# A change to a kernel

A Trainium2 kernel in Tile for eight cores. Each change is traced through the code before it is run; then its result is given, and at the end why.

## The reference

~~~python
import math
import jax, jax.numpy as jnp
from jax import lax
import numpy as np
D_MODEL = 2048
BATCH = 1
SEQ = 1024
DEPTH = 1
CHUNK = 64
HEAD_DIM = 64
N_HEADS = 16
N_KV_HEADS = 2
GROUP = N_HEADS // N_KV_HEADS
ATTN_WIDTH = N_HEADS * HEAD_DIM
KV_WIDTH = N_KV_HEADS * HEAD_DIM
WINDOW = 128
WINDOW_CHUNKS = WINDOW // CHUNK
BAND = WINDOW_CHUNKS * CHUNK
N_BUCKETS = 32
MAX_DISTANCE = 128
CONV_WIDTH = D_MODEL // 2
CONV_K = 3
D_MIX = ATTN_WIDTH + CONV_WIDTH
SPLIT_SIZES = (ATTN_WIDTH, KV_WIDTH, KV_WIDTH, ATTN_WIDTH,
               CONV_WIDTH, CONV_WIDTH, CONV_WIDTH, CONV_WIDTH)
SPLIT_POINTS = tuple(int(s) for s in np.cumsum(SPLIT_SIZES)[:-1])
IN_COLS = int(sum(SPLIT_SIZES))
EPS = 1e-6
NEG = -1e30
kernel_name = "hymba_swa_sink_shortconv_t5bias"
def rmsnorm(x, w):
    xf = x.astype(jnp.float32)
    y = xf * lax.rsqrt(jnp.mean(xf * xf, axis=-1, keepdims=True) + EPS)
    return (y * w.astype(jnp.float32)).astype(x.dtype)
def t5_bucket(rel):
    n = -rel
    half = N_BUCKETS // 2
    ret = (n < 0).astype(np.int32) * half
    n = np.abs(n)
    max_exact = half // 2
    nf = np.maximum(n, 1).astype(np.float32)
    large = max_exact + (np.log(nf / max_exact) / math.log(MAX_DISTANCE / max_exact)
                         * (half - max_exact)).astype(np.int32)
    large = np.minimum(large, half - 1)
    return ret + np.where(n < max_exact, n, large).astype(np.int32)
def band_bias(rel_bias):
    i = np.arange(CHUNK)[:, None]
    j = np.arange(BAND)[None, :]
    rel = j - (WINDOW_CHUNKS - 1) * CHUNK - i
    bucket = jnp.asarray(t5_bucket(rel))
    b = jnp.take(rel_bias.astype(jnp.float32), bucket, axis=0)
    return jnp.transpose(b, (2, 0, 1)).reshape(N_KV_HEADS, GROUP, CHUNK, BAND)
def make_band(t):
    parts = []
    for s in reversed(range(WINDOW_CHUNKS)):
        if s == 0:
            parts.append(t)
        else:
            pad = [(0, 0)] * t.ndim
            pad[1] = (s, 0)
            parts.append(jnp.pad(t, pad)[:, :-s])
    return jnp.concatenate(parts, axis=2)
def swa_sink_attention(q, k, v, sinks, rel_bias):
    b_, s_, _ = q.shape
    nc = s_ // CHUNK
    q = q.reshape(b_, nc, CHUNK, N_KV_HEADS, GROUP, HEAD_DIM)
    kb = make_band(k.reshape(b_, nc, CHUNK, N_KV_HEADS, HEAD_DIM))
    vb = make_band(v.reshape(b_, nc, CHUNK, N_KV_HEADS, HEAD_DIM))
    logits = jnp.einsum('bnqkgd,bnskd->bnkgqs', q, kb).astype(jnp.float32)
    logits = logits * (1.0 / math.sqrt(HEAD_DIM)) + band_bias(rel_bias)[None, None]
    key_back = (WINDOW_CHUNKS - 1) - jnp.arange(BAND) // CHUNK
    valid = jnp.arange(nc)[:, None] >= key_back[None, :]
    logits = jnp.where(valid[None, :, None, None, None, :], logits, NEG)
    sink = sinks.astype(jnp.float32).reshape(1, 1, N_KV_HEADS, GROUP, 1, 1)
    m = jnp.maximum(jnp.max(logits, axis=-1, keepdims=True), sink)
    p = jnp.exp(logits - m)
    denom = jnp.sum(p, axis=-1, keepdims=True) + jnp.exp(sink - m)
    p = (p / denom).astype(vb.dtype)
    o = jnp.einsum('bnkgqs,bnskd->bnqkgd', p, vb)
    return o.reshape(b_, s_, ATTN_WIDTH)
def short_gated_conv(h, c_gate, b_gate, conv_w, conv_b):
    u = c_gate * h
    up = jnp.pad(u, ((0, 0), (CONV_K - 1, 0), (0, 0)))
    s_ = u.shape[1]
    y = conv_b
    for t in range(CONV_K):
        y = y + conv_w[t] * up[:, t:t + s_]
    return b_gate * y
def setup_float32(seed: int = 0) -> dict:
    key = jax.random.key(0)
    ks = jax.random.split(key, 9)
    f32 = jnp.float32
    x = jax.random.normal(ks[0], (BATCH, SEQ, D_MODEL), f32)
    norm_w = 1.0 + 0.02 * jax.random.normal(ks[1], (DEPTH, D_MODEL), f32)
    w_in = jax.random.normal(ks[2], (DEPTH, D_MODEL, IN_COLS), f32) * D_MODEL ** -0.5
    sinks = jax.random.normal(ks[3], (DEPTH, N_HEADS), f32)
    conv_w = jax.random.normal(ks[4], (DEPTH, CONV_K, CONV_WIDTH), f32) * CONV_K ** -0.5
    conv_b = 0.01 * jax.random.normal(ks[5], (DEPTH, CONV_WIDTH), f32)
    w_out = jax.random.normal(ks[6], (DEPTH, D_MIX, D_MODEL), f32) * D_MIX ** -0.5
    rel_bias = 0.5 * jax.random.normal(ks[7], (N_BUCKETS, N_HEADS), f32)
    final_norm_w = 1.0 + 0.02 * jax.random.normal(ks[8], (D_MODEL,), f32)
    return {"x": x, "norm_w": norm_w, "w_in": w_in, "sinks": sinks,
            "conv_w": conv_w, "conv_b": conv_b, "w_out": w_out,
            "rel_bias": rel_bias, "final_norm_w": final_norm_w}
def reference_float32(x, norm_w, w_in, sinks, conv_w, conv_b, w_out, rel_bias, final_norm_w):
    for l in range(DEPTH):
        hn = rmsnorm(x, norm_w[l])
        proj = jnp.einsum('bsd,de->bse', hn, w_in[l])
        q, k, v, g_attn, h, c_gate, b_gate, g_conv = jnp.split(proj, SPLIT_POINTS, axis=-1)
        attn = swa_sink_attention(q, k, v, sinks[l], rel_bias)
        conv = short_gated_conv(h, c_gate, b_gate, conv_w[l], conv_b[l])
        mixed = jnp.concatenate([attn * jax.nn.silu(g_attn),
                                 conv * jax.nn.silu(g_conv)], axis=-1)
        x = x + jnp.einsum('bse,ed->bsd', mixed, w_out[l])
    return rmsnorm(x, final_norm_w)
_drawn_inputs = setup_float32
def setup_float32(seed=0):
    import zlib
    import numpy as np
    out = dict(_drawn_inputs(seed))
    spreads = {}
    factors = {'norm_w': 3.449, 'sinks': 64.0, 'conv_b': 61.587, 'final_norm_w': 8.186, 'rel_bias': 5.706}
    for name, (base, spread) in spreads.items():
        noise = np.random.default_rng([zlib.crc32(name.encode()), seed]).standard_normal(out[name].shape)
        drawn = base * np.exp(spread * noise) if base else spread * noise
        out[name] = __import__('jax').numpy.asarray(drawn.astype(out[name].dtype))
    for name, factor in factors.items():
        out[name] = (out[name] * factor).astype(out[name].dtype)
    return out
def setup_inputs():
    return {k: jnp.asarray(v).astype(jnp.bfloat16) for k, v in setup_float32(0).items()}
def reference(**inputs):
    out = reference_float32(**{k: v.astype(jnp.float32) for k, v in inputs.items()})
    return jax.tree.map(lambda v: v.astype(jnp.bfloat16), out)
~~~

## The kernel

This version passes the check below.

~~~python
import math
import numpy as np
import concourse.bass as bass
import concourse.tile as tile
from concourse import mybir
from concourse.masks import make_identity
from concourse.libnrt import PhysicalAddress, get_dma_mask_from_physical, logical_to_physical_core_id
from concourse.kernels.custom_comms.operand import DstId, remote_transfer
BF = mybir.dt.bfloat16
F32 = mybir.dt.float32
ALU = mybir.AluOpType
ACTF = mybir.ActivationFunctionType
AX = mybir.AxisListType
D = 2048
KT = 16
HALO = 64
TOK = 512
EPS = 1e-6
NEG8 = -8e30
def input_shard_spec():
    q = ("core_b", "hbm")
    return {
        "w_out": (None, None, q),
        "sinks": (None, q),
        "conv_w": (None, None, q),
        "conv_b": (None, q),
        "rel_bias": (None, q),
        "final_norm_w": (q,),
    }
def _onehot():
    rel = np.arange(192) - 127
    n = -rel
    half, me = 16, 8
    ret = (n < 0).astype(np.int32) * half
    n = np.abs(n)
    nf = np.maximum(n, 1).astype(np.float32)
    large = me + (np.log(nf / me) / math.log(128 / me) * (half - me)).astype(np.int32)
    large = np.minimum(large, half - 1)
    b = ret + np.where(n < me, n, large).astype(np.int32)
    e = np.zeros((32, 192), np.float32)
    e[b, np.arange(192)] = 8.0
    return e
HALF_GROUP = 4
ENGINES = 16
def _routes(parity):
    phys = [logical_to_physical_core_id(lg, parity, trn_type="TRN2") for lg in range(128)]
    table = {}
    for lg, ps in enumerate(phys):
        chip = lg - lg % 8
        rank = lg % 8
        first = chip + rank - rank % 4
        taken, group = 0, []
        for r in range(first, first + 4):
            pd = phys[r]
            free = get_dma_mask_from_physical(ps, pd) & ~taken
            eng = [e for e in range(ENGINES) if free >> e & 1][:4]
            assert len(eng) == 4
            m = sum(1 << e for e in eng)
            taken |= m
            group.append((pd, m))
        root = phys[chip]
        table[ps] = (rank, group, (root, get_dma_mask_from_physical(ps, root)))
    return table
def kernel(tc, ins, outs):
    nc = tc.nc
    x, w_in = ins["x"], ins["w_in"]
    out = outs[0]
    ET = mybir.EngineType
    routes = [_routes(0), _routes(1)]
    with (
        tc.sbuf_pool(name="sb", bufs=1) as sb,
        tc.sbuf_pool(name="wk", bufs=2) as wk,
        tc.psum_pool(name="ps", bufs=1) as ps,
        tc.tile_pool(name="dr", bufs=1, space=bass.MemoryType.DRAM) as dr,
        tc.manual_schedule(engines={ET.PE, ET.SP, ET.DVE, ET.Activation, ET.Pool}),
    ):
        warm = sb.tile([128, 512], BF, name="warm")
        nc.vector.memset(warm[:], 0.0)
        wps = ps.tile([128, 512], F32, tag="b7", name="wps")
        for _ in range(6):
            nc.tensor.matmul(wps[:], warm[:, 0:128], warm[:], start=True, stop=True)
        tabs = sb.tile([128, 2], F32, name="tabs")
        nc.vector.memset(tabs[:], 1.0)
        params = sb.tile([24, 128], BF, name="params")
        nc.scalar.dma_start(out=params[0:16, :], in_=ins["norm_w"][0].rearrange("(a b) -> a b", a=16))
        nc.scalar.dma_start(out=params[16:22, :], in_=ins["conv_w"][0].rearrange("t (a b) -> (t a) b", a=2))
        nc.scalar.dma_start(out=params[22:24, :], in_=ins["conv_b"][0].rearrange("(a b) -> a b", a=2))
        ident = sb.tile([128, 128], BF, name="ident")
        make_identity(nc, ident[:])
        pid_sp = nc.sync.partition_id()
        half_sp, cq_sp = pid_sp // 4, pid_sp % 4
        pid_g = nc.gpsimd.partition_id()
        cq_g = pid_g % 4
        pid_v = nc.vector.partition_id()
        half_v, cq_v = pid_v // 4, pid_v % 4
        xT = sb.tile([128, KT, HALO + TOK], BF, name="xT")
        Wkv = sb.tile([128, KT, 256], BF, tag="wA", name="Wkv")
        Wq = sb.tile([128, KT, 256], BF, tag="wB", name="Wq")
        Wg = sb.tile([128, KT, 2, 256], BF, tag="wC", name="Wg")
        Wc = sb.tile([128, KT, 3, 256], BF, name="Wc")
        wv = w_in[0].rearrange("(k p) c -> p k c", p=128)
        w5 = w_in[0][:, 1280:6400].rearrange("(k p) (s c) -> p k s c", p=128, s=5)
        csl = bass.ds(cq_sp * 256, 256)
        cslg = bass.ds(cq_g * 256, 256)
        ks = [(0, 1), (1, 2), (2, 4), (4, 8), (8, 12), (12, 16)]
        def load_x(k0, k1):
            nc.sync.dma_start_transpose(
                out=xT[:, k0:k1, HALO:], in_=x[0][bass.ds(half_sp * 512, 512), 128 * k0 : 128 * k1]
            )
        def load_kv(eng, k0, k1):
            eng.dma_start(out=Wkv[:, k0:k1, :], in_=wv[:, k0:k1, 1024:1280])
        load_kv(nc.scalar, 0, 2)
        nc.scalar.activation(tabs[:, 1:2], tabs[:, 0:1], ACTF.Silu)
        load_kv(nc.scalar, 2, 4)
        relb = sb.tile([32, 4], BF, name="relb")
        nc.scalar.dma_start(out=relb[:], in_=ins["rel_bias"][:, :])
        eh = nc.inline_tensor(_onehot(), name="t5_onehot")
        eh_sb = sb.tile([32, 192], F32, name="eh_sb")
        nc.scalar.dma_start(out=eh_sb[:], in_=eh[:, :])
        sink = sb.tile([128, 2], BF, name="sink")
        def load_g(eng, k0, k1, cs):
            if k1 - k0 == 1:
                eng.dma_start(out=Wg[:, k0, :, :], in_=w5[:, k0, 0:5:4, cs])
            else:
                for s in range(2):
                    eng.dma_start(out=Wg[:, k0:k1, s, :], in_=w5[:, k0:k1, 4 * s, cs])
        for k0, k1 in ks[:3]:
            load_g(nc.gpsimd, k0, k1, cslg)
        identf = sb.tile([128, 128], F32, name="identf")
        make_identity(nc, identf[:])
        for h in range(2):
            src = ins["sinks"][0].rearrange("(p h) -> h p", h=2)[h : h + 1, :]
            nc.gpsimd.dma_start(out=sink[64 * h : 64 * h + 64, :], in_=src.to_broadcast([64, 2]))
        ones = sb.tile([128, 2], F32, name="ones")
        nc.vector.memset(ones[:], 1.0)
        mhalf = sb.tile([128, 8], F32, name="mhalf")
        nc.vector.memset(mhalf[:], -0.5)
        epsb = sb.tile([128, 1], F32, name="epsb")
        nc.vector.memset(epsb[:], EPS)
        flags = sb.tile([128, 4], F32, name="flags")
        nc.vector.memset(flags[:, 0:1], 0.0)
        nc.vector.memset(flags[:, 1:2], 1.0)
        nc.vector.memset(flags[:, 2:3], NEG8)
        nc.vector.memset(flags[:, 3:4], 0.0)
        keep = sb.tile([128, 1], F32, name="keep")
        nc.vector.tensor_copy(keep[:], flags[:, bass.ds(half_v, 1)])
        negm = sb.tile([128, 1], F32, name="negm")
        nc.vector.tensor_copy(negm[:], flags[:, bass.ds(half_v + 2, 1)])
        pT_ps = ps.tile([128, 24], BF, tag="b7", name="pT_ps")
        nc.tensor.transpose(pT_ps[:], params[:], ident[0:24, 0:24])
        pT = sb.tile([128, 24], F32, name="pT")
        nc.vector.tensor_copy(pT[:], pT_ps[:])
        wps2 = ps.tile([128, 512], F32, tag="b6", name="wps2")
        for _ in range(2):
            nc.tensor.matmul(wps2[:], warm[:, 0:128], warm[:], start=True, stop=True)
        def load_group(k0, k1):
            load_x(k0, k1)
            nc.sync.dma_start(out=Wq[:, k0:k1, :], in_=wv[:, k0:k1, csl])
            if k0 >= 4:
                load_kv(nc.sync, k0, k1)
                load_g(nc.sync, k0, k1, csl)
        for k0, k1 in ks[:4]:
            load_group(k0, k1)
        relf = sb.tile([32, 4], F32, name="relf")
        t_sb = sb.tile([4, 192], BF, name="t_sb")
        xs0 = sb.tile([128, 2, HALO + TOK], BF, name="xs0")
        xs = [xs0[:, k] if k < 2 else xT[:, k] for k in range(KT)]
        acc = sb.tile([128, HALO + TOK], F32, name="acc")
        acc2 = sb.tile([128, TOK], F32, name="acc2")
        wkv = sb.tile([128, KT, 2, 64], BF, name="wkv")
        P1 = [ps.tile([128, TOK], F32, tag=f"b{i}", name=f"p1_{i}") for i in range(7)]
        def lhs1(i, k):
            if i == 0:
                return wkv[:, k, :, :].rearrange("p a b -> p (a b)")
            j = (i - 1) % 2
            if i < 3:
                return Wq[:, k, 128 * j : 128 * j + 128]
            return Wg[:, k, (i - 3) // 2, 128 * j : 128 * j + 128]
        def mm1(i, k):
            nc.tensor.matmul(P1[i][:], lhs1(i, k), xs[k][:, HALO:], start=(k == 0), stop=(k == KT - 1))
        sqs = {}
        def square(k):
            sq = wk.tile([128, TOK], F32, tag=f"w{k % 2}", name="sq")
            nc.scalar.activation(sq[:], xT[:, k, HALO:], ACTF.Square)
            sqs[k] = sq
        def scale(k):
            nc.vector.tensor_scalar(xs[k][:, HALO:], xT[:, k, HALO:], pT[:, k : k + 1], None, op0=ALU.mult)
        def accum(k):
            eng, a = (nc.vector, acc[:, HALO:]) if k % 2 == 0 else (nc.gpsimd, acc2[:])
            if k < 2:
                eng.tensor_copy(a, sqs[k][:])
            else:
                eng.tensor_add(a, a, sqs[k][:])
        def halo():
            sqh = sb.tile([128, KT, HALO], F32, name="sqh")
            nc.scalar.activation(sqh[:], xT[:, :, 0:HALO], ACTF.Square)
            nc.vector.tensor_tensor(
                xs0[:, :, 0:HALO], xT[:, 0:2, 0:HALO], pT[:, 0:2].unsqueeze(2).to_broadcast([128, 2, HALO]), op=ALU.mult
            )
            nc.vector.tensor_tensor(
                xT[:, 2:, 0:HALO], xT[:, 2:, 0:HALO], pT[:, 2:KT].unsqueeze(2).to_broadcast([128, KT - 2, HALO]), op=ALU.mult
            )
            nc.vector.tensor_reduce(acc[:, 0:HALO], sqh[:].rearrange("p k t -> p t k"), axis=AX.X, op=ALU.add)
        scr = dr.tile([4, 64, 192], BF, name="scr")
        bias = sb.tile([128, 2, 2, 128], BF, name="bias")
        def pick_kv(k0, k1):
            nc.vector.tensor_copy(
                wkv[:, k0:k1, :, :],
                Wkv[:, k0:k1, :].rearrange("p k (s h c) -> p k s h c", s=2, h=2)[:, :, :, bass.ds(cq_v // 2, 1), :].rearrange("p k s o c -> p k s (o c)"),
            )
        for k0, k1 in [(0, 2)] + ks[2:]:
            if k0 == 4:
                load_group(8, 12)
                nc.sync.dma_start_transpose(out=xT[:, :, 0:HALO], in_=x[0][bass.ds(half_sp * 448, 64), :])
                nc.sync.dma_start(out=scr[:], in_=t_sb[:].unsqueeze(1).to_broadcast([4, 64, 192]))
                load_group(12, 16)
                sf = scr[:].rearrange("h i u -> h (i u)")
                for p in range(2):
                    for h in range(2):
                        src = sf[2 * p + h : 2 * p + h + 1, 63 : 63 + 64 * 191].rearrange("o (i u) -> (o i) u", u=191)[:, 0:128]
                        nc.sync.dma_start(out=bias[64 * h : 64 * h + 64, 0, p, :], in_=src)
            if k0 == 12:
                halo()
            for k in range(k0, k1):
                square(k)
                scale(k)
                if k == k0:
                    pick_kv(k0, k1)
                if k >= 2:
                    accum(k - 2)
                if k < 12:
                    for i in (1, 2, 3, 4, 5, 6, 0):
                        mm1(i, k)
                if k == 3:
                    nc.vector.tensor_copy(relf[:], relb[:])
                    t_ps = ps.tile([4, 192], F32, tag="b7", name="t_ps")
                    nc.tensor.matmul(t_ps[:], relf[:], eh_sb[:], start=True, stop=True)
                    nc.vector.tensor_copy(t_sb[:], t_ps[:])
        accum(KT - 2)
        accum(KT - 1)
        nc.vector.tensor_add(acc[:, HALO:], acc[:, HALO:], acc2[:])
        def load_c(s, k0, k1):
            nc.sync.dma_start(out=Wc[:, k0:k1, s, :], in_=w5[:, k0:k1, 1 + s, csl])
        for s in range(3):
            for k0, k1 in ((0, 8), (8, 16)):
                load_c(s, k0, k1)
        wo = sb.tile([128, KT, 512], BF, name="wo")
        nc.sync.dma_start(out=wo[:], in_=ins["w_out"][0].rearrange("(k p) c -> p k c", p=128))
        xres = sb.tile([128, 4, 512], BF, name="xres")
        nc.sync.dma_start(
            out=xres[:],
            in_=x[0][bass.ds(half_sp * 512, 512), bass.ds(cq_sp * 512, 512)].rearrange("(t p) c -> p t c", p=128),
        )
        fw = sb.tile([128, 512], BF, name="fw")
        nc.sync.dma_start(out=fw[:], in_=ins["final_norm_w"].rearrange("(a b) -> a b", a=1).to_broadcast([128, 512]))
        for i in (0, 1):
            for k in range(12, KT):
                mm1(i, k)
        st = ps.tile([128, 8], F32, tag="b7", name="st")
        blk = [HALO, HALO + 128, HALO + 256, HALO + 384, 0]
        for j, b in enumerate(blk):
            nc.tensor.matmul(st[:, j : j + 1], acc[:, b : b + 128], ones[:, 0:1], start=True, stop=True, skip_group_check=True)
        r = sb.tile([128, 5], F32, name="r")
        nc.vector.tensor_scalar(r[:], st[:, 0:5], 1.0 / D, EPS, op0=ALU.mult, op1=ALU.add)
        nc.gpsimd.tensor_tensor(r[:], r[:], mhalf[:, 0:5], op=ALU.pow)
        bias0 = sb.tile([128, 2, 2, 128], BF, name="bias0")
        nc.vector.tensor_copy(bias[:, 1, :, :], bias[:, 0, :, :])
        nc.vector.tensor_copy(bias0[:], bias[:])
        nc.vector.tensor_scalar(bias0[:, 0, :, 0:64], bias[:, 0, :, 0:64], negm[:], None, op0=ALU.add)
        sinkf = sb.tile([128, 2], F32, name="sinkf")
        nc.vector.tensor_copy(sinkf[:], sink[:])
        for k in range(12, KT):
            mm1(2, k)
        RB = sb.tile([128, HALO + TOK], F32, name="RB")
        RBp = ps.tile([128, TOK], F32, tag="b7", name="RBp")
        for j in range(4):
            nc.tensor.matmul(RBp[:, 128 * j : 128 * j + 128], r[:, j : j + 1].to_broadcast([128, 128]), identf[:], start=True, stop=True, skip_group_check=True)
        nc.scalar.copy(RB[:, HALO:], RBp[:])
        for k in range(12, KT):
            mm1(3, k)
        hb = ps.tile([128, 2, HALO], F32, tag="b7", name="hb")
        nc.tensor.matmul(hb[:, 0, :], r[:, 4:5].to_broadcast([128, 128]), identf[:, 0:HALO], start=True, stop=True, skip_group_check=True)
        for k in range(KT):
            nc.tensor.matmul(hb[:, 1, :], lhs1(0, k), xs[k][:, 0:HALO], start=(k == 0), stop=(k == KT - 1), skip_group_check=True)
        nc.scalar.copy(RB[:, 0:HALO], hb[:, 0, :])
        for i in (4, 5, 6):
            for k in range(12, KT):
                mm1(i, k)
        kvT = sb.tile([128, HALO + TOK], BF, name="kvT")
        kT2 = sb.tile([128, HALO + TOK], BF, name="kT2")
        nc.vector.tensor_mul(kvT[:, HALO:], P1[0][:], RB[:, HALO:])
        qT = []
        for p in range(2):
            t = sb.tile([128, TOK], BF, name=f"qT{p}")
            nc.vector.tensor_mul(t[:], P1[1 + p][:], RB[:, HALO:])
            qT.append(t)
        nc.vector.tensor_mul(kvT[:, 0:HALO], hb[:, 1, :], RB[:, 0:HALO])
        nc.scalar.copy(kT2[64:128, :], kvT[0:64, :])
        sg = [sb.tile([128, TOK], BF, name=f"sg{i}") for i in range(4)]
        def silu(i):
            gs = wk.tile([128, TOK], F32, tag=f"gs{i % 2}", name="gs")
            nc.vector.tensor_mul(gs[:], P1[3 + i][:], RB[:, HALO:])
            nc.scalar.activation(sg[i][:], gs[:], ACTF.Silu)
        RB2 = sb.tile([128, HALO + TOK], F32, name="RB2")
        nc.gpsimd.tensor_mul(RB2[:], RB[:], RB[:])
        gv = Wg[:].rearrange("p (t r a) s c -> p t r (a s c)", t=2, r=8)
        yv = [
            Wkv[:].rearrange("p (r a) c -> p r (a c)", r=8),
            Wq[:].rearrange("p (r a) c -> p r (a c)", r=8),
            gv[:, 0],
            gv[:, 1],
        ]
        yss = sb.tile([128, 4, 8, 2], BF, name="yss")
        nc.gpsimd.memset(yss[:], 0.0)
        ysend = sb.tile([128, 4, 512], BF, name="ysend")
        ssend = sb.tile([128, 4, 2], BF, name="ssend")
        v_sb = sb.tile([128, 8, 64], BF, name="v_sb")
        PT = sb.tile([128, 16, 128], BF, name="PT")
        sst = {}
        def scores(s, bank):
            S = ps.tile([128, 2, 2, 128], F32, tag=bank, name="S")
            bt = bias0 if s == 0 else bias
            nc.tensor.matmul(S[:], ident[:], bt[:], start=True, stop=False, skip_group_check=True)
            for c in range(2):
                n = 2 * s + c
                for p in range(2):
                    for h in range(2):
                        r_ = slice(64 * h, 64 * h + 64)
                        kt = kvT if h == 0 else kT2
                        nc.tensor.matmul(
                            S[r_, c, p, :], qT[p][r_, 64 * n : 64 * n + 64], kt[r_, 64 * n : 64 * n + 128],
                            start=False, stop=True, skip_group_check=True,
                        )
            sst[s] = S
        def smax(s):
            S = sst[s]
            mx = wk.tile([128, 2, 2], F32, name="mx")
            nc.vector.tensor_reduce(mx[:], S[:], axis=AX.X, op=ALU.max)
            mm = wk.tile([128, 2, 2], F32, name="mm")
            nc.vector.scalar_tensor_tensor(
                mm[:], mx[:], 0.125, sinkf[:].unsqueeze(1).to_broadcast([128, 2, 2]), op0=ALU.mult, op1=ALU.max
            )
            nm = wk.tile([128, 2, 2], F32, name="nm")
            nc.vector.tensor_scalar(nm[:], mm[:], -1.0, None, op0=ALU.mult)
            sd = wk.tile([128, 2, 2], F32, name="sd")
            nc.vector.tensor_tensor(sd[:], sinkf[:].unsqueeze(1).to_broadcast([128, 2, 2]), mm[:], op=ALU.subtract)
            es = sb.tile([128, 2, 2], F32, name=f"es{s}")
            den = sb.tile([128, 2, 2], F32, name=f"den{s}")
            E = wk.tile([128, 2, 2, 128], F32, tag=f"w{s % 2}", name="E")
            for c in range(2):
                for p in range(2):
                    nc.scalar.activation(
                        E[:, c, p, :], S[:, c, p, :], ACTF.Exp, scale=0.125,
                        bias=nm[:, c, p : p + 1], accum_out=den[:, c, p : p + 1],
                    )
            nc.scalar.activation(es[:], sd[:], ACTF.Exp)
            sst[s] = (E, den, es)
        def snorm(s):
            E, den, es = sst[s]
            nc.vector.tensor_add(den[:], den[:], es[:])
            nc.vector.reciprocal(den[:], den[:])
            Pn = wk.tile([128, 2, 2, 128], BF, name="Pn")
            nc.gpsimd.tensor_tensor(Pn[:], E[:], den[:].unsqueeze(3).to_broadcast([128, 2, 2, 128]), op=ALU.mult)
            sst[s] = Pn
        def transp(s, bank):
            pt_ps = ps.tile([128, 4, 128], BF, tag=bank, name="pt_ps")
            for i in range(4):
                nc.tensor.transpose(pt_ps[:, i, :], sst[s][:, i // 2, i % 2, :], ident[:])
            nc.scalar.copy(PT[:, 4 * s : 4 * s + 4, :], pt_ps[:])
        m_at = [sb.tile([128, 2, 256], BF, name=f"m_at{t}") for t in range(2)]
        m_cA = sb.tile([128, 2, 256], BF, name="m_cA")
        m_cB = [sb.tile([128, 256], BF, name=f"m_cB{j}") for j in range(2)]
        r_at = [sb.tile([128, 4, 2, 256], BF, name=f"r_at{t}") for t in range(2)]
        r_cA = sb.tile([128, 4, 2, 256], BF, name="r_cA")
        r_cB = [sb.tile([128, 4, 256], BF, name=f"r_cB{j}") for j in range(2)]
        def values(t, bank):
            O = ps.tile([128, 2, 256], F32, tag=bank, name=f"O{t}")
            for n in range(4 * t, 4 * t + 4):
                for p in range(2):
                    for h in range(2):
                        nc.tensor.matmul(
                            O[64 * h : 64 * h + 64, p, 64 * n - 256 * t : 64 * n - 256 * t + 64], v_sb[:, n, :], PT[:, 2 * n + p, 64 * h : 64 * h + 64],
                            start=True, stop=True, skip_group_check=True,
                        )
            for p in range(2):
                nc.vector.tensor_mul(m_at[t][:, p, :], O[:, p, :], sg[p][:, 256 * t : 256 * t + 256])
        u = [sb.tile([128, 2 + TOK], F32, name=f"u{j}") for j in range(2)]
        class Conv:
            def __init__(self, part, j, dst):
                self.part, self.j, self.dst = part, j, dst
                self.t0 = HALO + 256 * part
                self.lo = self.t0 - 2 if part == 0 else self.t0
                self.nt = 258 if part == 0 else 256
            def mm(self, i):
                a, n = (self.t0, 256) if i == 2 else (self.lo, self.nt)
                t = ps.tile([128, 258], F32, tag=f"b{3 + i}", name="cps")
                for k in range(KT):
                    nc.tensor.matmul(t[:, 0:n], Wc[:, k, i, 128 * self.j : 128 * self.j + 128], xs[k][:, a : a + n], start=(k == 0), stop=(k == KT - 1))
                return t
            def h(self):
                hp = self.mm(0)
                self.hs = wk.tile([128, 258], F32, name="hs")
                nc.vector.tensor_mul(self.hs[:, 0 : self.nt], hp[:, 0 : self.nt], RB2[:, self.lo : self.lo + self.nt])
            def zpre(self):
                self.z = sb.tile([128, 256], F32, name=f"z{self.part}{self.j}")
                b0 = 256 * self.part
                nc.gpsimd.tensor_mul(self.z[:], RB[:, self.t0 : self.t0 + 256], sg[2 + self.j][:, b0 : b0 + 256])
            def c(self):
                j, b0 = self.j, 256 * self.part
                cp = self.mm(1)
                o = self.lo - HALO + 2
                nc.vector.tensor_mul(u[j][:, o : o + self.nt], self.hs[:, 0 : self.nt], cp[:, 0 : self.nt])
                if self.part == 0:
                    nc.vector.tensor_scalar(u[j][:, 0:2], u[j][:, 0:2], keep[:], None, op0=ALU.mult)
                cw = lambda t: pT[:, 16 + 2 * t + j : 17 + 2 * t + j]
                y = wk.tile([128, 256], F32, name="y")
                nc.scalar.activation(y[:], u[j][:, b0 : b0 + 256], ACTF.Identity, scale=cw(0), bias=pT[:, 22 + j : 23 + j])
                nc.vector.scalar_tensor_tensor(y[:], u[j][:, b0 + 1 : b0 + 257], cw(1), y[:], op0=ALU.mult, op1=ALU.add)
                nc.vector.scalar_tensor_tensor(y[:], u[j][:, b0 + 2 : b0 + 258], cw(2), y[:], op0=ALU.mult, op1=ALU.add)
                nc.vector.tensor_mul(self.z[:], y[:], self.z[:])
            def b(self):
                bp = self.mm(2)
                nc.vector.tensor_mul(self.dst, bp[:, 0:256], self.z[:])
        def lhs2(kk, T):
            t0 = 128 * T
            if kk < 8:
                return r_at[T // 2][:, kk // 2, kk % 2, t0 % 256 : t0 % 256 + 128]
            a, j = (kk - 8) % 4, (kk - 8) // 4
            if T < 2:
                return r_cA[:, a, j, t0 : t0 + 128]
            return r_cB[j][:, a, t0 - 256 : t0 - 128]
        def wrow(kk):
            if kk < 8:
                return kk
            return 8 + 2 * ((kk - 8) % 4) + (kk - 8) // 4
        def proj(T, c0, c1, bank):
            n = c1 - c0
            op = ps.tile([128, 512], F32, tag=bank, name=f"op{T}")
            for kk in range(KT):
                nc.tensor.matmul(op[:, 0:n], lhs2(kk, T), wo[:, wrow(kk), c0:c1], start=(kk == 0), stop=(kk == KT - 1))
            yf = wk.tile([128, 512], F32, tag="gs0", name="yf")
            nc.vector.tensor_add(yf[:, 0:n], op[:, 0:n], xres[:, T, c0:c1])
            junk = wk.tile([128, 512], F32, tag="w2", name="junk")
            ss = wk.tile([128, 1], F32, name="ss")
            nc.scalar.activation(junk[:, 0:n], yf[:, 0:n], ACTF.Square, accum_out=ss[:])
            nc.vector.tensor_mul(ysend[:, T, c0:c1], yf[:, 0:n], fw[:, c0:c1])
            return ss
        def sums(T, ss):
            nc.vector.tensor_copy(ssend[:, T, 0:1], ss[:])
            nc.vector.tensor_tensor(ssend[:, T, 1:2], ss[:], ssend[:, T, 0:1], op=ALU.subtract)
        def final(T):
            tot = wk.tile([128, 2], F32, name="tot")
            nc.vector.tensor_copy(yss[:, T, 0], ssend[:, T])
            nc.vector.tensor_reduce(tot[:], yss[:, T].rearrange("p (h a) o -> p h a o", h=2), axis=AX.XY, op=ALU.add)
            rs = wk.tile([128, 2], F32, name="rs")
            nc.scalar.activation(rs[:], tot[:], ACTF.Sqrt, scale=1.0 / D, bias=epsb[:])
            nc.vector.reciprocal(rs[:], rs[:])
            for h in range(2):
                o = yv[T][:, 4 * h : 4 * h + 4]
                if h == 0:
                    nc.vector.tensor_scalar(o[:, 0], ysend[:, T], rs[:, 0:1], None, op0=ALU.mult)
                    nc.vector.tensor_scalar(o[:, 1:4], o[:, 1:4], rs[:, 0:1], None, op0=ALU.mult)
                else:
                    nc.vector.tensor_scalar(o, o, rs[:, 1:2], None, op0=ALU.mult)
            with tc.If(pid_sp == 0, preferred_fallthrough_block=True):
                for h in range(2):
                    nc.sync.dma_start(
                        out=out[0][512 * h + 128 * T : 512 * h + 128 * T + 128, :].rearrange("p (a c) -> p a c", a=4),
                        in_=yv[T][:, 4 * h : 4 * h + 4],
                    )
        with tc.collective(
            replica_groups=[list(range(8))],
            shared_outs=[r_at[0][:], r_at[1][:], r_cA[:], r_cB[0][:], r_cB[1][:], Wkv[:], Wq[:], Wg[:], yss[:]],
            sems=10,
        ) as cc:
            def group_send(pieces):
                for arm in tc.SwitchCoreId([ET.Pool], n=256):
                    rank, group, _ = routes[arm.node_id_4 & 1][arm.pa.phys]
                    for s, src, dst in pieces:
                        transfers = []
                        for pd, m in group:
                            pa = PhysicalAddress.from_phys(pd)
                            transfers.append(remote_transfer(
                                dst_ids=[DstId(rid=pa.rid, pnc=pa.pnc)], dma_engine_mask=m,
                                remote_sem=cc.sems[s].sem, src=src, dst=dst[:, rank % 4],
                            ))
                        cc.remote_dma_fused(transfers)
                for s, src, dst in pieces:
                    cc.wait_inc(cc.sems[s], ENGINES, acquire=[dst])
            def root_send(pieces):
                for arm in tc.SwitchCoreId([ET.Pool], n=256):
                    table = routes[arm.node_id_4 & 1]
                    rank, _, (pd, m) = table[arm.pa.phys]
                    pa = PhysicalAddress.from_phys(pd)
                    for s, src, dst in pieces:
                        eng = [1 << e for e in range(ENGINES) if m >> e & 1]
                        n = len(eng) // len(src)
                        if rank:
                            cc.remote_dma_fused([
                                remote_transfer(
                                    dst_ids=[DstId(rid=pa.rid, pnc=pa.pnc)], dma_engine_mask=sum(eng[n * i : n * i + n]),
                                    remote_sem=cc.sems[s].sem, src=a, dst=b[:, rank],
                                )
                                for i, (a, b) in enumerate(zip(src, dst))
                            ])
                        else:
                            got = sum(bin(v[2][1]).count("1") for v in table.values() if v[2][0] == pd and v[0])
                            cc.wait_inc(cc.sems[s], got, acquire=dst)
            A0, A1 = Conv(0, 0, m_cA[:, 0, :]), Conv(0, 1, m_cA[:, 1, :])
            B0, B1 = Conv(1, 0, m_cB[0][:]), Conv(1, 1, m_cB[1][:])
            for i in range(4):
                silu(i)
            for cv in (A0, A1, B0, B1):
                cv.zpre()
            scores(0, "b7")
            smax(0)
            scores(1, "b0")
            smax(1)
            scores(2, "b1")
            scores(3, "b2")
            snorm(0)
            smax(2)
            A0.h()
            snorm(1)
            smax(3)
            nc.scalar.activation(tabs[:, 1:2], tabs[:, 0:1], ACTF.Sqrt)
            snorm(2)
            A0.c()
            snorm(3)
            A0.b()
            vt_ps = ps.tile([128, 8, 128], BF, tag="b6", name="vt_ps")
            for n in range(8):
                nc.tensor.transpose(vt_ps[:, n, :], kvT[:, 64 * n : 64 * n + 128], ident[:])
            nc.scalar.copy(v_sb[:], vt_ps[:, :, 64:128])
            transp(0, "b7")
            transp(1, "b0")
            A1.h()
            values(0, "b6")
            A1.c()
            A1.b()
            transp(2, "b1")
            transp(3, "b2")
            B0.h()
            values(1, "b7")
            B0.c()
            B0.b()
            group_send([(0, m_at[0][:], r_at[0][:]), (1, m_cA[:], r_cA[:]), (9, m_at[1][:], r_at[1][:]), (2, m_cB[0][:], r_cB[0][:])])
            sums(0, proj(0, 0, 512, "b0"))
            root_send([(4, [ysend[:, 0], ssend[:, 0]], [yv[0], yss[:, 0]])])
            sums(1, proj(1, 0, 512, "b1"))
            root_send([(5, [ysend[:, 1], ssend[:, 1]], [yv[1], yss[:, 1]])])
            B1.h()
            B1.c()
            B1.b()
            group_send([(3, m_cB[1][:], r_cB[1][:])])
            final(0)
            final(1)
            sums(2, proj(2, 0, 512, "b2"))
            root_send([(6, [ysend[:, 2], ssend[:, 2]], [yv[2], yss[:, 2]])])
            sa = proj(3, 0, 256, "b6")
            sb_ = proj(3, 256, 512, "b7")
            nc.vector.tensor_add(sb_[:], sa[:], sb_[:])
            sums(3, sb_)
            root_send([(7, [ysend[:, 3, 0:256]], [yv[3][:, :, 0:256]]), (8, [ysend[:, 3, 256:512], ssend[:, 3]], [yv[3][:, :, 256:512], yss[:, 3]])])
            final(2)
            final(3)
~~~

## The check

Each version is built for the chip and then run in the instruction-level simulator with its race detector on. The run must end, and the outputs must be finite and agree with the reference within bounds. A version can fail by a data race, a semaphore race, a deadlock, NaN or inf, wrong values, a read of memory that it has not written, or a refusal by the build. The simulator fills memory that was never written with NaN and refuses most reads of bytes that still belong to an earlier tile. Tile gives a tile its slot at its first write; tiles of one tag take their slots in the order in which the code first writes them, while other ready work may be reordered; a deadlock over slots is found when the kernel is built.

## Change 1, to the kernel above

~~~diff
--- before.py
+++ after.py
@@ -310,10 +310,12 @@
             gv[:, 0],
             gv[:, 1],
         ]
-        yss = sb.tile([128, 4, 8, 2], BF, name="yss")
+        ov = Wc[:].rearrange("p k s c -> p (k s c)").rearrange("p (o a c) -> p o a c", o=6, a=4)
+        yss = sb.tile([128, 4, 8, 2], F32, name="yss")
         nc.gpsimd.memset(yss[:], 0.0)
         ysend = sb.tile([128, 4, 512], BF, name="ysend")
-        ssend = sb.tile([128, 4, 2], BF, name="ssend")
+        ssend = sb.tile([128, 4, 2], F32, name="ssend")
+        nc.gpsimd.memset(ssend[:], 0.0)
         v_sb = sb.tile([128, 8, 64], BF, name="v_sb")
         PT = sb.tile([128, 16, 128], BF, name="PT")
         sst = {}
@@ -433,7 +435,7 @@
             if kk < 8:
                 return kk
             return 8 + 2 * ((kk - 8) % 4) + (kk - 8) // 4
-        def proj(T, c0, c1, bank):
+        def proj(T, c0, c1, bank, part=0):
             n = c1 - c0
             op = ps.tile([128, 512], F32, tag=bank, name=f"op{T}")
             for kk in range(KT):
@@ -441,32 +443,23 @@
             yf = wk.tile([128, 512], F32, tag="gs0", name="yf")
             nc.vector.tensor_add(yf[:, 0:n], op[:, 0:n], xres[:, T, c0:c1])
             junk = wk.tile([128, 512], F32, tag="w2", name="junk")
-            ss = wk.tile([128, 1], F32, name="ss")
-            nc.scalar.activation(junk[:, 0:n], yf[:, 0:n], ACTF.Square, accum_out=ss[:])
+            nc.scalar.activation(junk[:, 0:n], yf[:, 0:n], ACTF.Square, accum_out=ssend[:, T, part : part + 1])
             nc.vector.tensor_mul(ysend[:, T, c0:c1], yf[:, 0:n], fw[:, c0:c1])
-            return ss
-        def sums(T, ss):
-            nc.vector.tensor_copy(ssend[:, T, 0:1], ss[:])
-            nc.vector.tensor_tensor(ssend[:, T, 1:2], ss[:], ssend[:, T, 0:1], op=ALU.subtract)
         def final(T):
+            nc.vector.tensor_copy(yss[:, T, 0], ssend[:, T])
             tot = wk.tile([128, 2], F32, name="tot")
-            nc.vector.tensor_copy(yss[:, T, 0], ssend[:, T])
             nc.vector.tensor_reduce(tot[:], yss[:, T].rearrange("p (h a) o -> p h a o", h=2), axis=AX.XY, op=ALU.add)
             rs = wk.tile([128, 2], F32, name="rs")
             nc.scalar.activation(rs[:], tot[:], ACTF.Sqrt, scale=1.0 / D, bias=epsb[:])
             nc.vector.reciprocal(rs[:], rs[:])
-            for h in range(2):
-                o = yv[T][:, 4 * h : 4 * h + 4]
-                if h == 0:
-                    nc.vector.tensor_scalar(o[:, 0], ysend[:, T], rs[:, 0:1], None, op0=ALU.mult)
-                    nc.vector.tensor_scalar(o[:, 1:4], o[:, 1:4], rs[:, 0:1], None, op0=ALU.mult)
-                else:
-                    nc.vector.tensor_scalar(o, o, rs[:, 1:2], None, op0=ALU.mult)
+            o = [ov[:, (2 * T + h) % 6] for h in range(2)]
+            nc.vector.tensor_scalar(o[0][:, 0], ysend[:, T], rs[:, 0:1], None, op0=ALU.mult)
+            nc.vector.tensor_scalar(o[0][:, 1:4], yv[T][:, 1:4], rs[:, 0:1], None, op0=ALU.mult)
+            nc.vector.tensor_scalar(o[1], yv[T][:, 4:8], rs[:, 1:2], None, op0=ALU.mult)
             with tc.If(pid_sp == 0, preferred_fallthrough_block=True):
                 for h in range(2):
                     nc.sync.dma_start(
-                        out=out[0][512 * h + 128 * T : 512 * h + 128 * T + 128, :].rearrange("p (a c) -> p a c", a=4),
-                        in_=yv[T][:, 4 * h : 4 * h + 4],
+                        out=out[0][512 * h + 128 * T : 512 * h + 128 * T + 128, :].rearrange("p (a c) -> p a c", a=4), in_=o[h]
                     )
         with tc.collective(
             replica_groups=[list(range(8))],
@@ -493,19 +486,15 @@
                     rank, _, (pd, m) = table[arm.pa.phys]
                     pa = PhysicalAddress.from_phys(pd)
                     for s, src, dst in pieces:
-                        eng = [1 << e for e in range(ENGINES) if m >> e & 1]
-                        n = len(eng) // len(src)
                         if rank:
-                            cc.remote_dma_fused([
-                                remote_transfer(
-                                    dst_ids=[DstId(rid=pa.rid, pnc=pa.pnc)], dma_engine_mask=sum(eng[n * i : n * i + n]),
+                            for a, b in zip(src, dst):
+                                cc.remote_dma_fused([remote_transfer(
+                                    dst_ids=[DstId(rid=pa.rid, pnc=pa.pnc)], dma_engine_mask=m,
                                     remote_sem=cc.sems[s].sem, src=a, dst=b[:, rank],
-                                )
-                                for i, (a, b) in enumerate(zip(src, dst))
-                            ])
+                                )])
                         else:
                             got = sum(bin(v[2][1]).count("1") for v in table.values() if v[2][0] == pd and v[0])
-                            cc.wait_inc(cc.sems[s], got, acquire=dst)
+                            cc.wait_inc(cc.sems[s], got * len(src), acquire=dst)
             A0, A1 = Conv(0, 0, m_cA[:, 0, :]), Conv(0, 1, m_cA[:, 1, :])
             B0, B1 = Conv(1, 0, m_cB[0][:]), Conv(1, 1, m_cB[1][:])
             for i in range(4):
@@ -545,22 +534,22 @@
             B0.c()
             B0.b()
             group_send([(0, m_at[0][:], r_at[0][:]), (1, m_cA[:], r_cA[:]), (9, m_at[1][:], r_at[1][:]), (2, m_cB[0][:], r_cB[0][:])])
-            sums(0, proj(0, 0, 512, "b0"))
-            root_send([(4, [ysend[:, 0], ssend[:, 0]], [yv[0], yss[:, 0]])])
-            sums(1, proj(1, 0, 512, "b1"))
-            root_send([(5, [ysend[:, 1], ssend[:, 1]], [yv[1], yss[:, 1]])])
+            def both(T, *pieces):
+                return [(q, [ysend[:, T, a:b], ssend[:, T, i : i + 1]], [yv[T][:, :, a:b], yss[:, T, :, i : i + 1]]) for i, (q, a, b) in enumerate(pieces)]
+            proj(0, 0, 512, "b0")
+            root_send(both(0, (4, 0, 512)))
+            proj(1, 0, 512, "b1")
+            root_send(both(1, (5, 0, 512)))
+            final(0)
             B1.h()
             B1.c()
             B1.b()
             group_send([(3, m_cB[1][:], r_cB[1][:])])
-            final(0)
             final(1)
-            sums(2, proj(2, 0, 512, "b2"))
-            root_send([(6, [ysend[:, 2], ssend[:, 2]], [yv[2], yss[:, 2]])])
-            sa = proj(3, 0, 256, "b6")
-            sb_ = proj(3, 256, 512, "b7")
-            nc.vector.tensor_add(sb_[:], sa[:], sb_[:])
-            sums(3, sb_)
-            root_send([(7, [ysend[:, 3, 0:256]], [yv[3][:, :, 0:256]]), (8, [ysend[:, 3, 256:512], ssend[:, 3]], [yv[3][:, :, 256:512], yss[:, 3]])])
+            proj(2, 0, 512, "b2")
+            root_send(both(2, (6, 0, 512)))
+            proj(3, 0, 256, "b6")
+            proj(3, 256, 512, "b7", 1)
+            root_send(both(3, (7, 0, 256), (8, 256, 512)))
             final(2)
             final(3)
~~~

### Trace

1. Hunks in order.
 - `ov` is a new view of `Wc` (6 slots of 4x512). `yss` and `ssend` go BF to F32, and `ssend` gets a Pool memset.
 - `proj` gains `part`. The Square's `accum_out` now lands in `ssend[:, T, part : part + 1]`; tile `ss` and `sums` go away.
 - `final` writes its products to `ov[:, (2 * T + h) % 6]` instead of in place in `yv[T]`, and the output DMA reads them there.
 - `root_send` sends each (src, dst) pair as its own fused DMA with the full mask `m`; the wait becomes `got * len(src)`.
 - The call sequence: `both` builds the pieces, and `final(0)` moves from after the last `group_send` to before `B1.h()`. For T=3 the two partial sums travel in columns 0 and 1.

2. Shape of `ov`. `Wc` is [128, 16, 3, 256], so 12288 elements per partition. "(o a c)" with o=6 and a=4 gives c=512, so a slot is 2048 elements. One k of `Wc` takes 3·256 = 768 elements. Slot 0 is elements 0..2047, that is k=0, k=1 and the first 512 of k=2. Slot 1 is 2048..4095, ending inside k=5 (3840..4607). Both sides of the multiplies are bf16 in SBUF with partition start 0. `o[0][:, 1:4]` is [128, 3, 512] and matches `yv[T][:, 1:4]`. Legal for VectorE.

3. Sums path. Who writes `ssend` before it is read? `nc.gpsimd.memset(ssend[:], 0.0)` fills all of it, then `accum_out` fills column `part`. For T=0..2 only column 0 is non-zero; for T=3 both columns are written by the two `proj` calls. `yss` is memset too, so row 0 and the unsent columns start at zero. The reduce over a and o adds both columns, so the total is the full sum. Does `accum_out` overwrite or add? `den` is a fresh tile given to `accum_out` in `smax` without any fill, and those bytes start as NaN, so in the passing code the write replaces. Either way a zero start gives the same value. This part is sound, and more precise than the bf16 split.

4. Semaphores of `root_send`. For T=0: piece (4, [ysend 512, ssend 1], ...). A non-root core issues two fused DMAs, each on mask `m`, both to sem 4. Root computes `got` as the sum of mask bits over the other ranks whose root is this one, and waits for `got * 2`. Two transfers on all bits of `m` give twice those increments, if each masked engine increments once, as the old count implied. Can the count be met early by a mixture of the two DMAs? The wait is for the sum of all increments, so it is met only when everything has landed. The Trainium skill's page on DMA says an intermediate value tells nothing about which bytes landed but the full count does; here the full count is the one awaited. T=3 uses sems 7 and 8, each with two sources, and `len(src)` is 2 in both. The counts agree.

5. Destinations. `yss[:, T, :, i : i + 1]` indexed `[:, rank]` is [128, 1] F32, matching `ssend[:, T, i : i + 1]`. For `both(3, (7, 0, 256), (8, 256, 512))`, i=0 takes column 0 and i=1 takes column 1, matching `part` 0 and 1. `yv[3][:, :, a:b]` covers both halves. Consistent.

6. Could moving `final(0)` earlier deadlock? On root it needs sem 4 from all others, sent after their `proj(0)`. That needs `r_at[0]` and `r_cA`, sent by the first `group_send`, ahead of `B1.h()`, `B1.c()` and `B1.b()`. B1's piece is sem 3, needed only from T=2 onwards through `lhs2` with j=1 in `r_cB[1]`. So nothing that `final(0)` awaits depends on B1. It ends.

7. Now the `Wc` readers. `Conv.mm` does `Wc[:, k, i, 128 * self.j : 128 * self.j + 128]` for k in 0..15. A0, A1 and B0 are issued before the first `group_send`, so they read the weights. `B1 = Conv(1, 1, ...)` has its `B1.h()`, `B1.c()`, `B1.b()` issued after `final(0)`. Does `final(0)` write bytes that B1 then reads? With T=0, h=0 the slot is 0; h=1 gives slot 1. That is elements 0..4095.
 - B1.h, k=0: i=0, columns 128..255, elements 128..255: in slot 0.
 - B1.c, k=2: base 1536 + 256 + 128 = 1920..2047: the end of slot 0.
 - B1.h, k=5: 3840 + 128 = 3968..4095: the end of slot 1.
 - B1.c, k=5: 4224 onwards: intact.
 So for `h`, k=0..5 read overwritten bytes, and for `c` and `b`, k=0..4.

8. Does any order save the weights? Tile follows accesses in the traced order: the VectorE write into `Wc` precedes the TensorE read, so the matmul gets a wait on that write. The engines are also listed in `manual_schedule`. The dependency therefore forces the read after the overwrite. It is not a race; it is an ordered read of the wrong data. No reload of `Wc` is printed after `load_c`.

9. Is it only root? The multiplies in `final` stand outside `tc.If(pid_sp == 0, ...)`, so all cores write `ov`. On a non-root core `yv[0]` is the old `Wkv` weights, `rs[:, 0:1]` comes from its own sum, and `rs[:, 1:2]` is 1/sqrt(1e-6) = 1000. Slot 1 there becomes weights times about 1000: large but finite, not NaN. On root the slots hold normalised outputs. So on all eight cores about a third of B1's contraction uses foreign numbers.

10. Consequence. `m_cB[1]` is wrong on every core, goes through sem 3 into `r_cB[1]`, and `proj(2)` and `proj(3)` use it as the kk=12..15 stationary operand. Tokens 256..511 of each half come out wrong by far more than rounding. `final(0)` and `final(1)` themselves do not depend on B1.

11. Later reuse. T=1 takes slots 2 and 3, T=2 slots 4 and 5, T=3 slots 0 and 1 again: (6%6, 7%6). These run after `B1.b()`, so matmul reads come first, and the slot 0/1 writes of T=3 follow the T=0 output DMA as a tracked hazard. No further harm. SBUF growth is about 144 bytes, and `ss` is gone.

12. Weighing. The sums, the counts and the views hold. The certain fault is `final(0)` overwriting `Wc` k=0..5 before B1 multiplies by it, ordered on every schedule, so no race report is expected. The run should end with finite but wrong values for half of the tokens.

Verdict before the run: it gives wrong values (chance of passing: 3 in 100).

### Result

The version gave wrong values.

~~~text
AssertionError: relative error 1.002480e+00 > 2e-2
assert 1.0024803834801335 < 0.02
~~~

## Trying a fix

Step 7 found it: `final(0)` writes slots 0 and 1 of `ov` before B1 reads those bytes of `Wc`. Errors on tokens 256..511 of each half likely give the 1.002480 against 2e-2. Only `final(0)` must follow `B1.b()`; its other lines can stay.

~~~diff
--- before.py
+++ after.py
@@ -541,9 +541,9 @@
             proj(1, 0, 512, "b1")
             root_send(both(1, (5, 0, 512)))
-            final(0)
             B1.h()
             B1.c()
             B1.b()
             group_send([(3, m_cB[1][:], r_cB[1][:])])
+            final(0)
             final(1)
             proj(2, 0, 512, "b2")
~~~

Every matmul on `Wc` now precedes the first write through `ov`, so B1 multiplies by its own weights. T=1 and T=2 use other slots; T=3 reuses slots 0 and 1 behind the tracked T=0 output DMA. The doubled counts match two transfers per sender. No space is added. The remaining risk is a second fault in the split sends that the wrong values hid, which is small. Chance of passing: 93 in 100.

The patched version passed the check.

The pass confirms that B1's matmuls needed the old `Wc` bytes, and that the split sends and their counts hold in the simulator; the patched version was not run on a chip. The patch cures the fault and gives up only the early place of `final(0)`. "Only `final(0)` must follow `B1.b()`" is too narrow: `final(1)` writes slots 2 and 3 of `Wc` and already followed it. Another place to mend is the `o = [ov[...` line, with a destination outside `Wc` for T=0.

## Why change 1 failed

The deciding rule comes from the code: a view shares its tile's bytes, and ordering a read after a write does not preserve a value still needed. Before the change `final` wrote in place in `yv[T]` and never touched `Wc`, so its place relative to B1 could not alter the weights. The order in the code is the same on a chip, so B1 would multiply by overwritten weights there too; that was not run.

The trace in hindsight. The trace's forecast was right. Step 7 decided it, with steps 8 and 9 closing the race and root-only readings; its ranges recount correctly. Step 12's "`Wc` k=0..5" is a loose summary: at k=5 only h is lost, as step 7 has it. Step 4 rested on an assumption about increments per masked engine; the patched version keeps `got * len(src)` and passes, which settles it for the simulator. Step 3 inferred from `den` that `accum_out` replaces; nothing turned on it, since the columns start at zero.

To carry over. When results are redirected into a view of a weight tile, or such a write is moved earlier, list every later reader of the tile and compare element ranges. A tracked order between write and read rules out a race, not a lost value.
